# A change to a kernel

A Trainium2 kernel in raw Bass. Each change is traced through the code before it is run; then its result is given, and at the end why.

## The inputs

From the reference program:

~~~python
D_MODEL = 1024
BATCH = 1
SEQ = 1024
DEPTH = 1
CTX_LEN = 256
GRID_W = 64
N_MOD = 6
EPS = 1e-6
GLA_HEADS = 4
GLA_DK = 64
GLA_DV = 128
GLA_LR = 16
GLA_TAU = 16.0
GLA_CHUNK = 64
ML_HEADS = 4
ML_DH = 128
ML_CHUNK = 64
CONV_K = 3
N_GROUPS = 4
EXP_PER_GROUP = 8
N_EXPERTS = N_GROUPS * EXP_PER_GROUP
TOP_K = 2
D_EXPERT = 512
MOE_BLOCK = 128
GLA_QK_W = GLA_HEADS * GLA_DK
GLA_V_W = GLA_HEADS * GLA_DV
ML_W = ML_HEADS * ML_DH
MIX_W = GLA_V_W + ML_W
IN_SPLITS = (GLA_QK_W, GLA_QK_W, GLA_V_W, GLA_V_W, 2 * GLA_LR, 2 * ML_W, ML_W, ML_W, 2 * ML_HEADS, 2 * ML_HEADS)
IN_W = sum(IN_SPLITS)
D_MIX = 1024
HG_HEADS = 4
HG_KDIM = 128
HG_VDIM = 128
HG_WIDTH = HG_HEADS * HG_VDIM
HG_CHUNK = 64
SW_HEADS = 4
SW_HDIM = 64
SW_WIDTH = SW_HEADS * SW_HDIM
SW_PATTERNS = ((128, 1), (512, 4), (2048, 16))
SW_BLOCK = 128
RK_HEADS = 4
RK_HDIM = 64
RK_WIDTH = RK_HEADS * RK_HDIM
RK_DECAY_LORA = 64
RK_AAA_LORA = 64
RK_MV_LORA = 32
RK_GATE_LORA = 128
RK_GN_EPS = 64e-5
D_FF = 2816
def setup_inputs(seed=0):
    out = dict(first_inputs(seed))
    for name, value in second_inputs(seed + 1).items():
        if name != "x":
            out[name + "_2"] = value
    return out
def setup_inputs(seed=0):
    import zlib
    import numpy as np
    out = dict(_drawn_inputs(seed))
    spreads = {}
    factors = {'ml_conv_b': 8.0,
     'ml_i_b': 32.304,
     'ml_norm_g': 3.135,
     'router_group_b': 3.39,
     'router_expert_b': 4.132,
     'norm_mix_g_2': 3.732,
     'norm_ffn_g_2': 14.378,
     'norm_ple_g_2': 200.0,
     'final_norm_g_2': 22.097,
     'hgrn_gnorm_g_2': 25.276,
     'rwkv_w2_2': 8.0,
     'rwkv_a0_2': 4.74,
     'rwkv_a2_2': 4.954,
     'rwkv_k_k_2': 17.669,
     'rwkv_k_a_2': 3.34,
     'rwkv_ln_w_2': 200.0,
     'rwkv_ln_b_2': 200.0,
     'ffn_conv_b_2': 14.155,
     'ple_gate_2': 22.36,
     'p_2': 8.0,
     'ple_proj_2': 8.0}
    for name, (base, spread) in spreads.items():
        noise = np.random.default_rng([zlib.crc32(name.encode()), seed]).standard_normal(out[name].shape)
        drawn = base * np.exp(spread * noise) if base else spread * noise
        out[name] = jnp.asarray(drawn.astype(out[name].dtype))
    for name, factor in factors.items():
        out[name] = (out[name] * factor).astype(out[name].dtype)
    return out
~~~

## The kernel

This version passes the check below. Parts that the changes do not touch are left out, as marked.

~~~python
from contextlib import ExitStack, contextmanager
from dataclasses import dataclass
import math
import numpy as np
import concourse.bass as bass
from concourse import mybir
F32 = mybir.dt.float32
I32 = mybir.dt.int32
F32R = mybir.dt.float32r
ALU = mybir.AluOpType
ACT = mybir.ActivationFunctionType
AX = mybir.AxisListType
P = 128
D = 1024
KT = D // P
T = 1024
NCTX = 256
TALL = NCTX + T
TSCAN = TALL + NCTX
NCH = TALL // P
# ... lines 21 to 24 left out
NE, EPG, NG, DE = 32, 8, 4, 512
BR = 64
NBLK = 2 * T // BR + NE
# ... lines 28 to 57 left out
    mult = one((dist >= 0) & (dist <= 128)) + one((dist >= 0) & (dist % 4 == 0) & (dist <= 512)) \
# ... lines 59 to 61 left out
    last = levels + ("ident", "mean1024", "eps")
# ... lines 63 to 72 left out
    def __init__(self, eng, sem, base=0, n=0):
        self.eng, self.sem, self.base, self.n = eng, sem, base, n
# ... lines 75 to 81 left out
class Core:
    def __init__(self, nc, A, const_at, const, wide, out, stack):
        self.nc, self.A, self.out, self.stack = nc, A, out, stack
# ... lines 85 to 87 left out
    def sb(self, name, shape, dt=F32, stack=None, fill=True, packed=0):
        on = stack or self.stack
        tensor = on.enter_context(self.nc.sbuf_tensor(name, shape, dt))
        odd = -(math.prod(shape[1:]) + packed) % 64
        if odd and fill:
            on.enter_context(self.nc.sbuf_tensor(name + "_fill", [shape[0], odd], dt))
        return tensor
    def ps(self, name, shape, stack, dt=F32):
        return stack.enter_context(self.nc.psum_tensor(name + "_psum", shape, dt))
# ... lines 97 to 103 left out
    def sem(self, name):
        self.held.append(self.nc.alloc_semaphore(name))
        return self.held[-1]
    def dram(self, name, shape, dt=F32):
        self.scratch[name] = self.nc.dram_tensor(name, shape, dt, kind="Internal").ap()
# ... lines 109 to 126 left out
    def __init__(self, K, st, g, NR, homes=None):
        self.K, self.g, self.NR, self.NW = K, g, NR, 512
# ... lines 129 to 137 left out
        self.s_bias, self.s_mm, self.s_ev, self.s_t, self.s_col = (K.sem(f"{name}_{x}") for x in ("bias", "mm", "biased", "turned", "cols"))
# ... lines 139 to 179 left out
    K.const = K.sb("const", [P, K.const_dram.shape[1]], fill=False)
    K.vec_tiles = -(-sum(n for _, n in VECS) // P)
    K.cols = K.sb("cols", [P, K.vec_tiles * P])
    K.modcols = K.sb("modcols", [P, 64])
    K.col_at, at = {}, 0
    for name, n in VECS:
        K.col_at[name] = at
        at += n
def stage_enter(K):
    nc, A = K.nc, K.A
    total = sum(n for _, n in VECS)
    ntile, last = K.vec_tiles, total % P
# ... lines 192 to 196 left out
    with K.stage() as st:
        rows = [K.sb(f"vec_rows{i}", [P, P], stack=st) for i in range(ntile)]
# ... lines 199 to 204 left out
        pt = [K.ps(f"turn_ps{i}", [P, 2, BANK], st) for i in range(NB)]
        s_front, s_rest, s_rows, s_cond, s_tc, s_zero, s_sil, s_vec = (K.sem(f"enter_{x}") for x in ("const", "const_rest", "rows", "cond", "cond_turned", "zero", "silu", "vec_turned"))
        s_x = [K.sem(f"enter_x{i}") for i in range(NX)]
        s_t, s_c, s_sq, s_used, s_ln, s_rt, s_g = (K.sem(f"enter_{x}") for x in ("turned", "copied", "squares", "squares_used", "log", "rstd", "gain"))
# ... lines 209 to 332 left out
def half_norm(K, st, name, src, dst, gain, h, pm, ring=None, rstd=None):
# ... lines 334 to 338 left out
    s_sq, s_used, s_rt, s_n, s_hi, s_lo = (K.sem(f"{name}_{x}") for x in ("sq", "sq_used", "rstd", "normed", "hi", "lo"))
    to = lambda k: sq[k % NB][:] if parts else dst[:, k, :]
# ... lines 341 to 365 left out
def stage_norm(K, name, src, dst, ntok, gain, shift=None, scale=None, requests=None):
    W = min(512, ntok)
    parts = isinstance(dst, tuple)
    with K.stage() as st:
# ... lines 370 to 375 left out
        s_sq, s_used, s_rt, s_n, s_g, s_out, s_hi, s_lo = (
# ... lines 377 to 379 left out
        to = lambda h, k: tmp[k % NB][:] if parts else at(dst, h, k)
# ... lines 381 to 454 left out
def stage_gemm_f(K, name, groups, src, ntok, whole=None, residual=None, gcol=None, ctx=None, beside=None, first=None, following=None):
    npair = sum(g[1] for g in groups) // (2 * P)
    NT = ntok // BANK
    with K.stage() as st:
        U = range(2)
# ... lines 460 to 468 left out
        with K.nc.Block() as block:
            @block.sync
            def _(sp):
# ... lines 472 to 479 left out
                if following is not None:
                    raw, _, _, w = following
# ... lines 482 to 484 left out
            def _(dve):
                flat = residual[:].rearrange("p k t -> p (k t)") if residual is not None else None
                def weights(u, n):
# ... lines 488 to 514 left out
                if following is not None:
                    raw, high, low, w = following
# ... lines 517 to 541 left out
            if residual is None:
                @block.scalar
                def _(act):
                    base, stored = 0, 0
                    for w, ncol, dst, func, scale, with_ctx in groups:
                        n, ndma = (T + NCTX, 2) if with_ctx else (ntok, 1)
                        with act.Fori(0, ncol // (2 * P)) as i:
                            for u in U:
# ... lines 550 to 554 left out
                                rows = bass.ds(i * 2 * P + u * P, P)
# ... lines 556 to 564 left out
def stage_gemm_t(K, name, groups, toks, bufs=2, ready=None, outs=None):
    NB = 4
    with K.stage() as st:
# ... lines 568 to 575 left out
        stored = [0] * NB
# ... lines 577 to 628 left out
def stage_project(K, tiles):
# ... lines 630 to 632 left out
    NT, NH = len(tiles), T // BANK
# ... lines 634 to 636 left out
    with K.stage() as st:
        U = range(2)
        sb = lambda n, shape: K.sb(f"in1_{n}", shape, stack=st, fill=False)
# ... lines 640 to 652 left out
        s_up, s_gst, s_gin, s_lg, s_lb, s_la, s_lf, s_lst, s_cc, s_sum = (K.sem(f"in1_{x}") for x in ("up", "gates_stored", "gates_in", "logits", "biased", "log1p", "logdecay", "decay_stored", "columns_copied", "decay_sums"))
        s_ga, s_gv, s_gv0, s_end, s_chain, s_mp, s_mcol, s_ex, s_col, s_rows = (
# ... lines 655 to 660 left out
        end = [P - 1, 0]
# ... lines 662 to 666 left out
        with nc.Block() as block:
# ... lines 668 to 703 left out
            def _(sp):
                def weights(t):
# ... lines 706 to 785 left out
            def _(dve):
                def weights(t):
# ... lines 788 to 889 left out
            def _(act):
# ... lines 891 to 925 left out
                stored = [0, 0]
# ... lines 927 to 948 left out
def stage_values(K, name, groups, gkT, toks):
# ... lines 950 to 952 left out
    R, W, NB, NR, NC, NK = 16, 64, 4, 3, D // P, 4
# ... lines 954 to 957 left out
    with K.stage() as st:
        U = range(2)
        sb = lambda n, shape: K.sb(f"{name}_{n}", shape, stack=st)
# ... lines 961 to 964 left out
        rows = sb("key_rows", [P, NCH, P])
        pm = [K.ps(f"{name}_ps{i}", [P, BANK], st) for i in range(NB)]
        pt = K.ps(f"{name}_turn", [P, 12, P], st)
        s_w, s_o = [K.sem(f"{name}_w{i}") for i in range(NR)], [K.sem(f"{name}_o{i}") for i in range(NB)]
        s_in, s_cs = ([K.sem(f"{name}_{n}{u}") for u in U] for n in ("conv_in", "conv_stored"))
        s_z, s_wh, s_wl, s_mm, s_ev, s_tap, s_ctx, s_act, s_t, s_tc, s_ts, s_gk = (K.sem(f"{name}_{n}") for n in (
            "zero", "wh", "wl", "mm", "ev", "taps", "ctx_taps", "silu", "turned", "rows", "rows_stored", "gkeys"))
        stored = [0] * NB
        with nc.Block() as block:
# ... lines 974 to 979 left out
            def _(sp):
                def weights(g, ks):
# ... lines 982 to 988 left out
                def image(j):
# ... lines 990 to 995 left out
                    raw = mk[j * P:(j + 1) * P, NCTX:TALL] if j < NK else mq[c, :]
# ... lines 997 to 1043 left out
            def _(act):
                def weights(g):
# ... lines 1046 to 1096 left out
            def _(dve):
                def weights(g):
# ... lines 1099 to 1132 left out
def stage_gla(K):
# ... lines 1134 to 1148 left out
    with K.stage() as st:
# ... lines 1150 to 1167 left out
        arrived = lambda k: sum(loads(m) for m in range(k % NB, k + 1, NB))
# ... lines 1169 to 1350 left out
def stage_mlstm(K):
    nc = K.nc
    qk, vT, kT, rows = K.scratch["mqkF"], K.scratch["vT"], K.scratch["mkT"], K.scratch["ml_rows"]
# ... lines 1354 to 1364 left out
    with K.stage() as st:
# ... lines 1366 to 1384 left out
        arrived = lambda k: sum(loads(m) for m in range(k % NB, k + 1, NB))
# ... lines 1386 to 1389 left out
        with nc.Block() as block:
# ... lines 1391 to 1504 left out
            def _(dve):
# ... lines 1506 to 1517 left out
                for k, (j, d) in enumerate(units):
# ... lines 1519 to 1530 left out
                    end = P - 1 if d == 0 else 0
# ... lines 1532 to 1542 left out
def stage_out(K, name, w, x, tiles, gcol=None, part=None):
    NR, NF, NV, NG, AHEAD = 3, 3, 4, 3, 2
# ... lines 1545 to 1550 left out
    with K.stage() as st:
        U = range(2)
# ... lines 1553 to 1558 left out
        slot = lambda n: n if n < 3 else (n - 3) % 2
        before = lambda n: [m for m in range(n) if slot(m) == slot(n)]
# ... lines 1561 to 1568 left out
        s_wh, s_wl, s_c, s_cd, s_sq, s_mean, s_ln, s_rs, s_st, s_val, s_hi, s_lo = (K.sem(f"{name}_{n}") for n in (
# ... lines 1570 to 1576 left out
        with K.nc.Block() as block:
            @block.sync
            def _(sp):
                def weights(n):
                    if before(n):
                        sp.wait_ge(s_wl, before(n)[-1] + 1)
                    sp.dma_start(wt[slot(n)], w[:, n * P:(n + 1) * P].rearrange("(k p) n -> p k n", p=P)).then_inc(s_w[slot(n)], 16)
# ... lines 1584 to 1614 left out
            def _(act):
                def arrived(i):
                    if i in loaded:
                        n = loaded.index(i)
                        act.wait_ge(s_v[n % NV], 16 * (n // NV + 1))
# ... lines 1620 to 1639 left out
                def high(i):
# ... lines 1641 to 1644 left out
                    act.activation(x[0][:, tiles[i].k, :].bitcast(F32R), final(i), ACT.Copy).then_inc(s_hi, 1)
# ... lines 1646 to 1654 left out
            def _(pe):
# ... lines 1656 to 1674 left out
                def product(n, i, first, last):
                    k = tiles[i].k
                    for h in U:
                        t = slice(h * BANK, (h + 1) * BANK)
                        mm = matmul3(pe, pm[n % NF][:, h, :], (wh[n % NF][:, k, :], wl[n % NF][:, k, :]), (x[0][:, k, t], x[1][:, k, t]),
                                     start=first, stop=last)
                    if last:
# ... lines 1682 to 1704 left out
            def _(dve):
                def weights(n):
                    dve.wait_ge(s_w[slot(n)], 16 * (len(before(n)) + 1))
                    if n >= NF:
                        dve.wait_ge(s_o[n % NF], n // NF)
                    split(dve, wt[slot(n)], wh[n % NF][:], wl[n % NF][:], s_wh, n + 1).then_inc(s_wl, 1)
# ... lines 1711 to 1717 left out
                def finished(i):
# ... lines 1719 to 1721 left out
                    r, step = rank[i], Count(dve, s_st, 0, steps(i))
# ... lines 1723 to 1740 left out
                for n in range(NF):
                    weights(n)
# ... lines 1743 to 1749 left out
                for n in range(N):
                    if n + NF < N:
                        weights(n + NF)
# ... lines 1753 to 1766 left out
def mixer_one(K):
# ... lines 1768 to 1770 left out
    K.mixstack = K.stack.enter_context(ExitStack())
    K.csil = K.sb("cond_silu", [P, 8, 2], stack=K.mixstack, fill=False)
    K.mlcol = K.sb("ml_cols", [P, 3, 2, NCH, 4], stack=K.mixstack, fill=False)
    K.ecol = K.sb("gla_decay_cols", [P, 2 * NCH, 2, 2], stack=K.mixstack, fill=False)
    K.gains = K.sb("n1_gains", [P, 2, KT], stack=K.mixstack, packed=16 + 24 * NCH + 8 * NCH)
    with ExitStack() as norm:
        pair = lambda n, t: tuple(K.sb(f"{n}_{x}", [P, KT, t], stack=norm) for x in ("hi", "lo"))
        K.x, K.ctx = pair("hN", T), pair("ctxN", NCTX)
        rows = norm.enter_context(ExitStack())
        K.ctxF = K.sb("ctxF", [P, KT, NCTX], stack=rows)
# ... lines 1781 to 1787 left out
        stage_project(K, cols(GQ, 256, gq, ACT.Copy, 0.125, False) + cols(GK, 256, gk, ACT.Copy, 1.0, True)
                      + cols(MQK + 512, 512, mk, ACT.Copy, 1.0, True) + cols(MQK, 512, mq, ACT.Copy, 1.0, False)
                      + cols(GG, 512, ggF, ACT.Silu, 1.0, False) + cols(MO, 512, moF, ACT.Sigmoid, 1.0, False))
        rows.close()
# ... lines 1792 to 1794 left out
    K.mixF = K.sb("mixF", [P, KT, T], stack=K.mixstack)
# ... lines 1796 to 1803 left out
def stage_route(K):
    nc, A = K.nc, K.A
    xrows = K.dram("moe_x", [T, D])
    NT, NU = T // P, 2 * T // P
    NL = NG + NE
    NS, FAR = NBLK + 2, 65536.0
    with K.stage() as st:
        sb = lambda n, shape, dt=F32: K.sb(f"route_{n}", shape, dt, stack=st)
        rw, rb, lg = K.route_w, K.route_b, sb("logits", [P, NT, NL])
        lgt = sb("logits_t", [NL, 2, BANK])
        trow = [sb(f"rows{i}", [P, D]) for i in range(NT)]
        gmax, ge, gsum, idx = sb("gmax", [P, NT]), sb("gexp", [P, NT, NG]), sb("gsum", [P, NT]), sb("idx", [P, NT])
        oh4, em, cand = sb("group", [P, NT, NG]), sb("masked", [P, NT, NE]), sb("cand", [P, NT, NE])
        v = sb("top", [P, 2, NT])
        oh, pre = sb("onehot", [P, NU, NE]), sb("prefix", [P, NU, NE])
        cnt, cnti = sb("count", [P, NE]), sb("count_i", [P, NE], I32)
        nb, bend, base = sb("blocks", [P, NE]), sb("blk_end", [P, NE]), sb("base", [P, NE])
        dest, desti, parti = sb("dest", [P, NU]), sb("dest_i", [P, NU], I32), sb("dest_part", [P, 2, NU], I32)
        part = sb("part", [P, 2, NU])
        low, high = sb("low", [P, NU, P]), sb("high", [P, NU, NS])
        past, owner = sb("past", [P, NS, NE]), sb("owner", [P, NS])
        far, wrap, yf, side = sb("far", [P, NS]), sb("wrap", [P, NS]), sb("slot", [P, NS]), sb("side", [P, 1])
        pt = [K.ps(f"route_turn{i}", [P, 2, BANK], st) for i in range(2)]
        pl2 = [K.ps(f"route_logits{h}", [P, BANK], st) for h in range(2)]
        pm = K.ps("route_mix", [P, BANK], st)
        pl = pm[:, 0:NT * NL].rearrange("p (t n) -> p t n", n=NL)
        pc, pv = pm[:, NT * NL:NT * NL + NE], pm[:, NT * NL + NE:NT * NL + NE + NS]
        pr = K.ps("route_rank", [P, NU, NE], st)
        s_lt, s_lc, s_lg, s_t, s_tc, s_step, s_ex, s_oh, s_rank, s_tot, s_hot, s_slot, s_st = (
            K.sem(f"route_{x}") for x in ("logits_t", "logits_copied", "logits", "turned", "copied", "step", "exp", "onehot", "rank",
                                          "count", "hot", "slot", "stored"))
        iota = K.c("iota")
        iota32 = iota[:, 0:NE]
        bc = lambda ap, n: ap.unsqueeze(2).to_broadcast([P, ap.shape[1], n])
        tok = lambda h: slice(64 * h, 64 * h + NL)
        with nc.Block() as block:
            @block.sync
            def _(sp):
                for i in range(NT):
                    sp.wait_ge(s_tc, i + 1)
                    sp.dma_start(xrows[i * P:(i + 1) * P, :], trow[i][:]).then_inc(s_st, 16)
                sp.wait_ge(s_st, 16 * NT)
            @block.tensor
            def _(pe):
                def turn(i):
                    for k in range(KT):
                        mm = pe.transpose(pt[i % 2][:, k // 4, (k % 4) * P:(k % 4 + 1) * P], K.hN[:, k, i * P:(i + 1) * P], K.c("ident"))
                    mm.then_inc(s_t, 1)
                for k in range(KT):
                    for h in range(2):
                        mm = pe.matmul(pl2[h][tok(h), :], rw[:, k, :], K.hN[:, k, h * BANK:(h + 1) * BANK], start=k == 0, stop=k == KT - 1)
                mm.then_inc(s_lt, 1)
                turn(0)
                pe.wait_ge(s_lc, 2)
# ... lines 1858 to 1860 left out
                mm.then_inc(s_lg, 1)
                for i in range(1, NT):
                    if i >= 2:
                        pe.wait_ge(s_tc, i - 1)
                    turn(i)
                pe.wait_ge(s_oh, 2)
                pe.matmul(pr[:].rearrange("p u e -> p (u e)"), K.c("before"), oh[:].rearrange("p u e -> p (u e)"), start=True, stop=False)
                pe.matmul(pr[:].rearrange("p u e -> p (u e)"), K.c("ones"), pre[:].rearrange("p u e -> p (u e)"),
                          start=False, stop=True).then_inc(s_rank, 1)
                pe.matmul(pc, K.c("ones"), pre[:, NU - 1, :], start=True, stop=False)
                pe.matmul(pc, K.c("ones"), oh[:, NU - 1, :], start=False, stop=True).then_inc(s_tot, 1)
                for u in range(NU):
                    if u in (0, NU // 2):
                        pe.wait_ge(s_hot, 2 if u == 0 else 4)
                    mm = pe.matmul(pv, low[:, u, :], high[:, u, :], start=u == 0, stop=u == NU - 1)
                mm.then_inc(s_slot, 1)
            @block.scalar
            def _(act):
                act.preload_act_table_set("exp_and_others")
                act.wait_ge(s_lt, 1)
                act.activation(lgt[:, 1, :], pl2[1][tok(1), :], ACT.Copy).then_inc(s_lc, 1)
                for i in range(NT):
                    act.wait_ge(s_t, i + 1)
                    act.activation(trow[i][:], pt[i % 2][:].rearrange("p a b -> p (a b)"), ACT.Copy).then_inc(s_tc, 1)
                    if i == 0:
                        act.wait_ge(s_step, 3)
                        act.activation(ge[:], ge[:], ACT.Exp).then_inc(s_ex, 1)
                act.wait_ge(s_ex, 2)
                act.activation(v[:, 1, :], v[:, 1, :], ACT.Exp).then_inc(s_ex, 1)
            @block.vector
            def _(dve):
                step = Count(dve, s_step)
# ... lines 1893 to 1899 left out
                dve.wait_ge(s_lt, 1)
                dve.tensor_copy(lgt[:, 0, :], pl2[0][tok(0), :]).then_inc(s_lc, 1)
                dve.wait_ge(s_lg, 1)
# ... lines 1903 to 1914 left out
                for k in range(2):
                    o = oh[:, k * NT:(k + 1) * NT, :]
                    step(dve.tensor_reduce(v[:, k, :], em[:], AX.X, ALU.max))
                    step(dve.tensor_tensor(o, em[:], bc(v[:, k, :], NE), ALU.is_equal))
                    first_of(o, NE, o)
# ... lines 1920 to 1925 left out
                dve.sem_inc(s_oh, 2)
                dve.wait_ge(s_ex, 1)
# ... lines 1928 to 1930 left out
                dve.sem_inc(s_ex, 1)
                dve.wait_ge(s_tot, 1)
# ... lines 1933 to 1937 left out
                step(dve.tensor_tensor_scan(bend[:], K.c("ones")[:, 0:NE], nb[:], 0.0, ALU.mult, ALU.add))
                step(dve.tensor_tensor(base[:], bend[:], nb[:], ALU.subtract))
                step(dve.tensor_scalar(base[:], base[:], float(BR), None, ALU.mult))
                dve.wait_ge(s_rank, 1)
                step(dve.tensor_tensor(pre[:], pr[:], base[:].unsqueeze(1).to_broadcast([P, NU, NE]), ALU.add))
# ... lines 1943 to 1945 left out
                step(dve.tensor_scalar(parti[:, 0, :], desti[:], BR - 1, None, ALU.bitwise_and))
# ... lines 1947 to 1951 left out
                for h in range(2):
                    u = slice(h * NU // 2, (h + 1) * NU // 2)
                    for a in range(2):
                        dve.tensor_tensor(low[:, u, a * BR:(a + 1) * BR], iota[:, 0:BR].unsqueeze(1).to_broadcast([P, NU // 2, BR]),
                                          bc(lo[:, u], BR), ALU.is_equal).then_inc(s_hot, 1)
                dve.wait_ge(s_ex, 3)
                step(dve.tensor_scalar(v[:, 0, :], v[:, 1, :], 1.0, None, ALU.add))
                step(dve.reciprocal(v[:, 0, :], v[:, 0, :]))
                step(dve.tensor_tensor(K.moe_w[:, 0, :], v[:, 0, :], gsum[:], ALU.mult))
                step(dve.tensor_tensor(K.moe_w[:, 1, :], K.moe_w[:, 0, :], v[:, 1, :], ALU.mult))
                step(dve.tensor_tensor(past[:], iota[:, 0:NS].unsqueeze(2).to_broadcast([P, NS, NE]),
                                       bend[:].unsqueeze(1).to_broadcast([P, NS, NE]), ALU.is_ge))
# ... lines 1964 to 1969 stand in the diff
                step(dve.tensor_scalar(far[:], pv, 0.5, FAR, ALU.is_lt, ALU.mult))
                step(dve.scalar_tensor_tensor(yf[:], pv, -1.0, far[:], ALU.add, ALU.add))
                step(dve.tensor_scalar(wrap[:], pv, float(T) + 0.5, -float(T), ALU.is_gt, ALU.mult))
                step(dve.tensor_reduce(side[:], K.c("ident")[:, BR:P], AX.X, ALU.add))
                step(dve.tensor_scalar(far[:], yf[:], 2.0, side[:], ALU.mult, ALU.add))
                step(dve.tensor_copy(K.moe_yi[:], far[:]))
                step(dve.tensor_tensor(yf[:], yf[:], wrap[:], ALU.add))
                step(dve.tensor_scalar(far[:], yf[:], 2.0, side[:], ALU.mult, ALU.add))
                step(dve.tensor_copy(K.moe_xi[:], far[:]))
NCHUNK = KT + DE // P
NEARLY = 13
def request_expert(K, eng, dst, c, e, sem):
    w1, w2 = K.A["expert_w_in"][0].rearrange("e k n -> (e k) n"), K.A["expert_w_out"][0].rearrange("e k n -> (e k) n")
    w = w1[bass.ds(e * D + c * P, P), :] if c < KT else w2[bass.ds(e * DE + (c - KT) * P, P), :]
    eng.dma_start(dst, w).then_inc(sem, 16)
def stage_experts(K):
    nc = K.nc
    HALF = D // 2
    xrows = K.scratch["moe_x"].rearrange("t (a d) -> (t a) d", a=2)
    yb = K.dram("moe_y", [2 * T, D]).rearrange("t (a d) -> (t a) d", a=2)
    KE, FH = DE // P, DE // 2
    UP, DOWN = range(KT), range(KT, NCHUNK)
# ... lines 1992 to 2007 stand in the diff
                                        "y", "y_free", "stored"))
# ... lines 2009 to 2038 stand in the diff
                        following(i * 2 + (u + 2), u, i * 16 + 32)
            @block.gpsimd
            def _(pool):
                def gather(at):
                    pool.indirect_dma_start(xr[:], None, xrows, bass.IndirectOffsetOnAxis(ap=at, axis=0),
                                            bounds_check=2 * T - 1, oob_is_err=False).then_inc(s_x, 16)
                def scatter(at):
                    pool.indirect_dma_start(yb, bass.IndirectOffsetOnAxis(ap=at, axis=0), y[:], None,
                                            bounds_check=4 * T - 1, oob_is_err=False).then_inc(s_st, 16)
# ... lines 2048 to 2050 left out
                n = count(pool)
# ... lines 2052 to 2056 left out
                scatter(K.moe_yi[:, NBLK + 1:NBLK + 2])
                pool.wait_ge(s_t, 1)
                gather(K.moe_xi[:, 1:2])
                gated(0)
                pool.wait_ge(s_t, 2)
                gather(K.moe_xi[:, 2:3])
                with pool.Fori(0, n - 1) as i:
                    gated(i + 1)
                    pool.wait_ge(s_st, i * 16 + 16)
                    pool.sem_inc(s_yfree, 1)
                    pool.wait_ge(s_t, i + 3)
                    pool.tensor_copy(cx[:], K.moe_xi[:, bass.ds(i + 3, 1)]).then_inc(s_at, 1)
                    pool.wait_ge(s_at, i * 2 + 2)
                    pool.sem_inc(s_go, 1)
                    gather(cx[:])
                    pool.tensor_copy(cy[:], K.moe_yi[:, bass.ds(i, 1)]).then_inc(s_at, 1)
                    pool.wait_ge(s_at, i * 2 + 3)
                    pool.wait_ge(s_ye, i + 2)
                    pool.sem_inc(s_go, 1)
                    scatter(cy[:])
                pool.wait_ge(s_st, n * 16)
                pool.sem_inc(s_yfree, 1)
                pool.tensor_copy(cy[:], K.moe_yi[:, bass.ds(n - 1, 1)]).then_inc(s_at, 1)
                pool.wait_ge(s_at, n * 2)
                pool.sem_inc(s_go, 1)
                pool.wait_ge(s_ye, n + 1)
                pool.sem_inc(s_go, 1)
                scatter(cy[:])
                pool.wait_ge(s_st, n * 16 + 16)
                pool.wait_ge(s_x, n * 16 + 32)
            @block.tensor
            def _(pe):
                def turn(b):
                    pe.wait_ge(s_x, b * 16 + 16)
                    for k in range(KT // 2):
                        mm = pe.transpose(pt[:, k, :], xr[:, k * P:(k + 1) * P], K.c("ident"))
                    mm.then_inc(s_t, 1)
                def up(b, e):
                    pe.wait_ge(s_xt, b + 1)
                    for c in UP:
                        pe.wait_ge(s_have[c], e + 1)
                        f = w[:, c, :].rearrange("p (a f) -> p a f", a=2)
                        for j in U:
                            mm = pe.matmul(pu[lanes(j), :, :], xt[:, c % (KT // 2), lanes(c // (KT // 2))], f[:, :, j * FH:(j + 1) * FH],
                                           start=c == 0, stop=c == KT - 1)
                        mm.then_inc(s_used[c], 1)
                def turn_h(b):
                    pe.wait_ge(s_h, b + 1)
# ... lines 2105 to 2116 stand in the diff
                        mm.then_inc(s_used[c], 1)
                n = count(pe)
                turn(0)
                up(0, 0)
# ... lines 2121 to 2132 stand in the diff
                    act.wait_ge(s_t, b + 1)
                    act.activation(xt[:], pt[:], ACT.Copy).then_inc(s_xt, 1)
                def silu(b):
                    act.wait_ge(s_used[KT - 1], b + 1)
                    act.activation(h[:], pu[:, 0, :], ACT.Silu).then_inc(s_up, 1)
                    act.activation(hu[:], pu[:, 1, :], ACT.Copy).then_inc(s_sg, 1)
                def h_copied(b):
                    act.wait_ge(s_ht, b + 1)
                    act.activation(ht[:], ph[:], ACT.Copy).then_inc(s_htc, 1)
                def copy_out(b):
# ... lines 2143 to 2160 stand in the diff
    yb = K.scratch["moe_y"]
    NT, NB, NQ = T // P, 3, 4
    QT = T // NQ
    with K.stage() as st:
        U = range(2)
        sb = lambda n, shape: K.sb(f"comb_{n}", shape, stack=st)
        a = [[sb(f"{k}_{u}", [P, D]) for u in range(NB)] for k in range(2)]
# ... lines 2168 to 2170 left out
        pt = [K.ps(f"comb_ps{u}", [P, 2, 4, P], st) for u in U]
        means_of = [K.ps(f"comb_means{q}", [P, 2, QT], st) for q in range(NQ)]
        s_g = [[K.sem(f"comb_in{k}{u}") for u in range(NB)] for k in range(2)]
        s_m, s_w, s_t, s_h, s_gn, s_sq, s_st, s_ln, s_rt, s_x, s_hi, s_lo = (K.sem(f"comb_{n}") for n in (
# ... lines 2175 to 2177 left out
        with nc.Block() as block:
            @block.sync
            def _(sp):
                for i in range(NT):
                    if i >= NB:
                        sp.wait_ge(s_t, i - NB + 1)
# ... lines 2184 to 2189 left out
            def _(act):
                def weighted(i):
                    act.wait_ge(s_g[1][i % NB], 16 * (i // NB + 1))
                    act.activation(a[1][i % NB][:], a[1][i % NB][:], ACT.Copy, scale=K.moe_w[:, 1, i:i + 1]).then_inc(s_m, 1)
                def squares(q):
                    act.wait_ge(s_h, 2 * q + 2)
                    if q >= 2:
                        act.wait_ge(s_st, q - 1)
                    act.activation(sq[q % 2][:], cols(K.hF, q), ACT.Square).then_inc(s_sq, 1)
                def roots(q):
                    act.wait_ge(s_st, q + 1)
# ... lines 2201 to 2205 left out
                def high(q):
                    act.wait_ge(s_x, 8 * q + 8)
                    act.activation(cols(x[0], q).bitcast(F32R), tmp[q % 2][:], ACT.Copy).then_inc(s_hi, 1)
# ... lines 2209 to 2225 left out
            def _(dve):
# ... lines 2227 to 2231 left out
                def added(i):
                    dve.wait_ge(s_t, i + 1)
                    for k in range(KT):
                        h = K.hF[:, k, i * P:(i + 1) * P]
                        ins = dve.scalar_tensor_tensor(h, pt[i % 2][:, k // 4, k % 4, :], gcol[:, k:k + 1], h, ALU.mult, ALU.add)
# ... lines 2237 to 2270 left out
            def _(pe):
                def turn(i):
# ... lines 2273 to 2276 left out
                    for k in range(KT):
                        mm = pe.transpose(pt[u][:, k // 4, k % 4, :], a[0][i % NB][:, k * P:(k + 1) * P], K.c("ident"))
                    mm.then_inc(s_t, 1)
                def means(q):
# ... lines 2281 to 2288 left out
                    mm.then_inc(s_st, 1)
# ... lines 2290 to 2297 left out
def moe(K):
    mc = K.modcols
    g = lambda n: K.cols[:, K.col_at[n]:K.col_at[n] + 8]
    plan = K.mixer_norm = K.stack.enter_context(ExitStack())
# ... lines 2302 to 2307 stand in the diff
            K.hN = K.sb("hN2", [P, KT, T], stack=norm)
            K.route_w, K.route_b = K.sb("route_w", [P, KT, NG + NE], stack=norm), K.sb("route_b", [P, NG + NE], stack=norm)
            def requests(sp, s_in):
                for n, w, b in ((slice(0, NG), "router_group_w", "router_group_b"), (slice(NG, NG + NE), "router_expert_w", "router_expert_b")):
                    sp.dma_start(K.route_w[:, :, n], K.A[w][0].rearrange("(k p) n -> p k n", p=P)).then_inc(s_in, 16)
                    sp.dma_start(K.route_b[:, n], K.A[b][0].partition_broadcast(P)).then_inc(s_in, 16)
                for c in range(NEARLY):
                    request_expert(K, sp, K.exp_raw[c], c % NCHUNK, c // NCHUNK, s_in)
# ... lines 2316 to 2322 stand in the diff
    stage_combine(K, x, mc[:, 40:48], g("final_norm_g"), g("norm_mix_g_2"))
    return x
HQ, HF_, HI, HG, BQ, BK, BV, CIN = 0, 512, 1024, 1536, 2048, 2304, 2560, 2816
LEVELS = (1, 2, 4, 8, 16, 32, 64)
def stage_hgrn(K):
# ... lines 2328 to 2330 left out
    H, NC, NL = 4, T // P, len(LEVELS)
    NS = NL + 1
    NU = H * NC
    HALF = NC // 2
    with K.stage() as st:
        U = range(2)
        sb = lambda n, shape: K.sb(f"hg_{n}", shape, stack=st)
# ... lines 2338 to 2344 left out
        pt, psu = K.ps("hg_turn", [P, HALF, P], st), K.ps("hg_su", [P, P], st)
        s_x, s_qv, s_st = ([K.sem(f"hg_{n}{u}") for u in U] for n in ("x_in", "qv_in", "stored"))
# ... lines 2347 to 2353 left out
        with nc.Block() as block:
            @block.sync
            def _(sp):
                for h in range(H):
                    w, rows = h % 2, slice(h * P, (h + 1) * P)
                    if h >= 2:
                        sp.wait_ge(s_b, h - 1)
                    sp.dma_start(x[w][:], fF[rows, :]).then_inc(s_x[w], 16)
                    if h >= 2:
                        sp.wait_ge(s_o, NC * (h - 1))
                    sp.dma_start(q[w][:], qF[rows, :]).then_inc(s_qv[w], 16)
                    sp.dma_start(vt[w][:], vT[:, rows].rearrange("(c t) v -> t c v", t=P)).then_inc(s_qv[w], 16)
            @block.gpsimd
            def _(pool):
# ... lines 2368 to 2370 left out
                for h in range(H):
                    for n in U:
                        pool.wait_ge(s_oc, 2 * h + n + 1)
                        pool.dma_start(out[h * P:(h + 1) * P, n * BANK:(n + 1) * BANK], od[n][:]).then_inc(s_st[n], 16)
                for n in U:
                    pool.wait_ge(s_st[n], H * 16)
            @block.scalar
            def _(act):
# ... lines 2379 to 2390 left out
                def keys_turned(h, n):
# ... lines 2392 to 2394 left out
                    act.activation(keT[h % 2][:, n * HALF:(n + 1) * HALF, :], pt[:], ACT.Copy).then_inc(s_ktc, 1)
# ... lines 2396 to 2414 left out
                def copied(h, n):
                    act.wait_ge(s_o, NC * h + HALF * (n + 1))
                    if h:
                        act.wait_ge(s_st[n], 16 * h)
                    act.activation(od[n][:], po[n][:].rearrange("p c t -> p (c t)"), ACT.Copy).then_inc(s_oc, 1)
# ... lines 2420 to 2435 left out
            def _(dve):
# ... lines 2437 to 2447 left out
                def prelude(h, s):
# ... lines 2449 to 2467 left out
                    elif s == 2:
# ... lines 2469 to 2471 left out
                        last = chunks(b[:])[:, :, P - 1:P].to_broadcast([P, NC, P])
                        dve.tensor_tensor(chunks(ke[:]), last, chunks(nb[:]), ALU.add).then_inc(s_kd, 1)
# ... lines 2474 to 2562 left out
def stage_windows(K):
# ... lines 2564 to 2566 left out
    NT = T // P
# ... lines 2568 to 2570 left out
    with K.stage() as st:
        U = range(2)
# ... lines 2573 to 2580 left out
        pt = K.ps("win_t", [P, 2, BANK], st)
        po = [K.ps(f"win_out{u}", [P, BANK], st) for u in U]
        s_zero, s_qk, s_mask, s_v, s_s, s_m, s_x, s_pt, s_pc, s_o, s_r, s_n, s_ft, s_st = (K.sem(f"win_{n}") for n in (
# ... lines 2584 to 2586 left out
        with nc.Block() as block:
            @block.sync
            def _(sp):
# ... lines 2590 to 2596 left out
                for a in U:
                    sp.wait_ge(s_fc[a], 1)
                    sp.dma_start(out[a * P:(a + 1) * P, :], oF[a][:]).then_inc(s_st, 16)
# ... lines 2600 to 2688 left out
def stage_rwkv_prep(K):
    nc, A = K.nc, K.A
    cin = K.scratch["cin"]
    NC, MID = T // RK_CH, RK_CH // 2 - 1
    DECAY = -float(np.exp(-0.5))
    with K.stage() as st:
        sb = lambda n, shape: K.sb(f"rp_{n}", shape, stack=st)
        raw = [sb(f"raw_{n}", [P, T + 1]) for n in ("r", "k", "v", "ranks", "gate")]
# ... lines 2697 to 2704 left out
        s_z, s_w, s_zc, s_in, s_mix, s_low, s_z3, s_sig, s_gc, s_vec, s_kk, s_sq, s_n, s_max, s_rt, s_e, s_bp, s_used, s_out = (
# ... lines 2706 to 2831 left out
def stage_rwkv(K):
    nc = K.nc
    f, y = K.rk, K.rk_y
    HD, NT, NL = 64, T // P, 5
    LV = (2, 4, 8, 16, 32)
    with K.stage() as st:
        sb = lambda n, shape: K.sb(f"rks_{n}", shape, stack=st)
        U = range(3)
# ... lines 2840 to 2849 left out
        s_d, s_fab, s_a, s_ab, s_fk, s_kk, s_t, s_tc, s_xt, s_xi, s_w, s_m, s_xx, s_x, s_kv, s_ra, s_sx, s_sxc, s_mn, s_ms, s_up, s_S, s_z, s_yz, s_y = (
# ... lines 2851 to 3072 left out
def mixer_two(K, x):
    A = K.A
# ... lines 3075 to 3091 left out
    with ExitStack() as mixed:
        K.rk_bonus, K.rk_gate, K.rk_y = (K.sb(f"rk_{n}", [P, 2, T], stack=mixed) for n in ("bonus", "gate", "y"))
# ... lines 3094 to 3098 left out
        rows = lambda n, u: K.scratch[n][u * P:(u + 1) * P, :]
# ... lines 3100 to 3102 left out
def stage_ffn_half(K, x, actT, halo, h, gain, own=None):
    up, down = K.A["ffn_up_2"][0], K.A["ffn_down_2"][0]
    NJ = NFF // P
    tok = slice(h * BANK, (h + 1) * BANK)
    with K.stage() as st:
        U = G = range(2)
# ... lines 3109 to 3121 left out
        with ExitStack() as squares:
            ring = [K.sb(f"up{h}_sq{n}", [P, BANK], stack=squares) for n in range(4)]
# ... lines 3124 to 3130 left out
        with K.nc.Block() as block:
# ... lines 3132 to 3243 left out
            def _(dve):
                def weights(g, n):
# ... lines 3246 to 3304 left out
def stage_embed(K, x):
    nc, A = K.nc, K.A
    NP, NT, NR, NO, NH = 2, T // P, 3, 4, T // BANK
# ... lines 3308 to 3312 left out
    with K.stage() as st:
        U = range(2)
# ... lines 3315 to 3317 left out
        hN, ring = K.sb("out_normed", [P, KT, BANK], stack=st), [K.sb(f"out_sq{i}", [P, BANK], stack=st) for i in range(4)]
        rstd = [K.sb(f"out_rstd{u}", [P, BANK], stack=st) for u in U]
        pg, pp = ([K.ps(f"ple_{n}{u}", [P, BANK], st) for u in U] for n in ("g", "p"))
        pt, pn = [K.ps(f"out_turn{i}", [P, BANK], st) for i in range(NR)], K.ps("out_mean", [P, BANK], st)
# ... lines 3322 to 3324 left out
        s_p, s_t, s_hi, s_src = (K.sem(f"ple_{n}") for n in ("in", "turned", "src_hi", "src"))
# ... lines 3326 to 3331 left out
        with nc.Block() as block:
# ... lines 3333 to 3456 left out
            def _(dve):
                def weights(n):
# ... lines 3459 to 3507 left out
        K = Core(nc, A, const_at, const, wide, out, stack)
        K.hF = K.sb("hF", [P, KT, T])
# ... lines 3510 to 3513 left out
def kernel(**inputs):
# ... lines 3515 to 3519 left out
    for name, a in inputs.items():
        a = np.ascontiguousarray(a)
        if a.size:
            arrays[f"in_{name}"] = a
            A[name] = nc.dram_tensor(f"in_{name}", a.shape, mybir.dt.from_np(a.dtype), kind="ExternalInput").ap()
# ... lines 3525 to 3531 left out
~~~

## The check

Each version is built for the chip and then run in the instruction-level simulator with its race detector on. The run must end, and the outputs must be finite and agree with the reference within bounds. A version can fail by a data race, a semaphore race, a deadlock, NaN or inf, wrong values, a read of memory that it has not written, or a refusal by the build. The simulator fills memory that was never written with NaN and refuses most reads of bytes that still belong to an earlier tile.

## Change 1, to the kernel above

~~~diff
--- before.py
+++ after.py
@@ -1964,6 +1964,8 @@
                 step(dve.tensor_reduce(owner[:], past[:], AX.X, ALU.add))
                 step(dve.tensor_scalar(owner[:], owner[:], float(NE - 1), None, ALU.min))
                 step(dve.tensor_copy(K.blk_of[:], owner[:]))
+                step(dve.tensor_scalar(K.blk_slot[:], K.blk_of[:], 1, None, ALU.bitwise_and))
+                step(dve.tensor_scalar(K.blk_slot[:], K.blk_slot[:], NCHUNK, None, ALU.mult))
                 step(dve.memset(K.blk_at[:], 0))
                 step(dve.tensor_copy(K.blk_at[:, 1:NE + 1], bend[:]))
                 dve.wait_ge(s_slot, 1)
@@ -1992,16 +1994,15 @@
     with K.stage() as st:
         U = range(2)
         sb = lambda n, shape, dt=F32: K.sb(f"exp_{n}", shape, dt, stack=st)
+        ring = sb("w_raw", [P, 2 * NCHUNK, 2 * DE])
         w = sb("w", [P, NCHUNK, 2 * DE])
-        late = sb("w_raw_late", [P, 2 * NCHUNK - NEARLY, 2 * DE])
-        ring = [*K.exp_raw, *(late[:, c, :] for c in range(2 * NCHUNK - NEARLY))]
-        raw = [ring[0:NCHUNK], ring[NCHUNK:2 * NCHUNK]]
         xr, xt = sb("rows", [P, HALF]), sb("x", [P, KT // 2, P])
         h, hu, ht, y = sb("h", [P, FH]), sb("h_up", [P, FH]), sb("h_turned", [P, KE // 2, P]), sb("y", [P, HALF])
         cx, cy = (K.sb(f"exp_{n}", [P, 1], I32, stack=st, fill=False) for n in ("x_at", "y_at"))
         pt, pu, ph, py = (K.ps(f"exp_{n}", [P, *shape], st) for n, shape in (
             ("turn", [KT // 2, P]), ("up", [2, FH]), ("turn_h", [KE // 2, P]), ("down", [BANK])))
         s_raw = [[K.sem(f"exp_w_raw{u}_{c}") for c in range(NCHUNK)] for u in U]
+        s_down = [K.sem(f"exp_w_down{k}") for k in range(KE)]
         s_have, s_used = ([K.sem(f"exp_{n}{c}") for c in range(NCHUNK)] for n in ("w", "w_used"))
         s_at, s_go, s_x, s_t, s_xt, s_up, s_sg, s_h, s_ht, s_htc, s_ye, s_yfree, s_st = (
             K.sem(f"exp_{n}") for n in ("row_numbers", "row_numbers_in", "rows", "turned", "x", "up", "silu", "h", "h_turned", "h_copied",
@@ -2009,30 +2010,46 @@
         lanes = lambda j: slice(j * BR, (j + 1) * BR)
         count = lambda eng: eng.value_load(K.blk_at[0:1, NE:NE + 1], min_val=NE, max_val=NBLK)
         expert = lambda eng, b: eng.value_load(K.blk_of[0:1, bass.ds(b, 1)], min_val=0, max_val=NE - 1)
+        slot = lambda eng, b: eng.value_load(K.blk_slot[0:1, bass.ds(b, 1)], min_val=0, max_val=NCHUNK)
         with nc.Block() as block:
             @block.sync
             def _(sp):
+                def request(u, c, e):
+                    request_expert(K, sp, ring[:, u * NCHUNK + c, :], c, e, s_raw[u][c])
+                def following(i, u):
+                    e = i * 2 + (u + 2)
+                    for c in UP:
+                        sp.wait_ge(s_have[c], i * 2 + (u + 1))
+                        request(u, c, e)
+                    end = sp.value_load(K.blk_at[0:1, bass.ds(i * 2 + (u + 1), 1)], min_val=1, max_val=NBLK)
+                    for c in DOWN:
+                        sp.wait_ge(s_down[c - KT], end)
+                        request(u, c, e)
                 for n in range(NEARLY):
                     sp.sem_inc(s_raw[n // NCHUNK][n % NCHUNK], 16)
                 for n in range(NEARLY, 2 * NCHUNK):
-                    request_expert(K, sp, ring[n], n % NCHUNK, n // NCHUNK, s_raw[n // NCHUNK][n % NCHUNK])
+                    request(n // NCHUNK, n % NCHUNK, n // NCHUNK)
                 with sp.Fori(0, NE // 2 - 1) as i:
                     for u in U:
-                        for c in range(NCHUNK):
-                            sp.wait_ge(s_have[c], i * 2 + (u + 1))
-                            request_expert(K, sp, raw[u][c], c, i * 2 + (u + 2), s_raw[u][c])
+                        following(i, u)
             @block.vector
             def _(dve):
                 def copied(u, c, n):
                     dve.wait_ge(s_raw[u][c], n)
-                    dve.tensor_copy(w[:, c, :], raw[u][c]).then_inc(s_have[c], 1)
+                    dve.tensor_copy(w[:, c, :], ring[:, u * NCHUNK + c, :]).then_inc(s_have[c], 1)
+                def arrived(u, n):
+                    for c in DOWN:
+                        dve.wait_ge(s_raw[u][c], n)
+                        dve.sem_inc(s_have[c], 1)
                 def following(e, u, n):
                     begin = dve.value_load(K.blk_at[0:1, bass.ds(e, 1)], min_val=1, max_val=NBLK)
-                    for c in range(NCHUNK):
+                    for c in UP:
                         dve.wait_ge(s_used[c], begin)
                         copied(u, c, n)
-                for c in range(NCHUNK):
+                    arrived(u, n)
+                for c in UP:
                     copied(0, c, 16)
+                arrived(0, 16)
                 following(1, 1, 16)
                 with dve.Fori(0, NE // 2 - 1) as i:
                     for u in U:
@@ -2105,12 +2122,12 @@
                     for k in range(KE // 2):
                         mm = pe.transpose(ph[:, k, :], h[:, k * P:(k + 1) * P], K.c("ident"))
                     mm.then_inc(s_ht, 1)
-                def down(b, e):
+                def down(b):
                     pe.wait_ge(s_htc, b + 1)
                     pe.wait_ge(s_ye, b + 1)
                     for c in DOWN:
                         k = c - KT
-                        pe.wait_ge(s_have[c], e + 1)
+                        pe.wait_ge(s_down[k], b + 1)
                         for j in U:
                             mm = pe.matmul(py[lanes(j), :], ht[:, k % (KE // 2), lanes(k // (KE // 2))], w[:, c, j * HALF:(j + 1) * HALF],
                                            start=k == 0, stop=k == KE - 1)
@@ -2121,12 +2138,11 @@
                 turn(1)
                 turn_h(0)
                 with pe.Fori(0, n - 1) as i:
-                    last, this = expert(pe, i), expert(pe, i + 1)
-                    up(i + 1, this)
+                    up(i + 1, expert(pe, i + 1))
                     turn(i + 2)
-                    down(i, last)
+                    down(i)
                     turn_h(i + 1)
-                down(n - 1, NE - 1)
+                down(n - 1)
             @block.scalar
             def _(act):
                 def turned(b):
@@ -2143,18 +2159,28 @@
                     act.wait_ge(s_used[NCHUNK - 1], b + 1)
                     act.wait_ge(s_yfree, b + 1)
                     act.activation(y[:], py[:], ACT.Copy).then_inc(s_ye, 1)
+                def down_weights(b, e, r):
+                    for k in range(KE):
+                        act.wait_ge(s_have[KT + k], e + 1)
+                        act.wait_ge(s_used[KT + k], b)
+                        act.activation(w[:, KT + k, :], ring[:, bass.ds(r + (KT + k), 1), :].rearrange("p o n -> p (o n)"), ACT.Copy).then_inc(s_down[k], 1)
                 act.preload_act_table_set("silu_and_others")
                 n = count(act)
                 act.sem_inc(s_ye, 1)
                 turned(0)
+                for k in range(KE):
+                    act.wait_ge(s_have[KT + k], 1)
+                    act.activation(w[:, KT + k, :], ring[:, KT + k, :], ACT.Copy).then_inc(s_down[k], 1)
                 silu(0)
                 turned(1)
                 h_copied(0)
                 with act.Fori(0, n - 1) as i:
+                    e, r = expert(act, i + 1), slot(act, i + 1)
                     silu(i + 1)
                     turned(i + 2)
                     copy_out(i)
                     h_copied(i + 1)
+                    down_weights(i + 1, e, r)
                 copy_out(n - 1)
 def stage_combine(K, x, gcol, g1, g2):
     nc = K.nc
@@ -2302,6 +2328,7 @@
     K.moe_w = K.sb("moe_w", [P, 2, T // P], stack=plan)
     K.moe_xi, K.moe_yi = (K.sb(f"moe_{x}_rows", [P, NBLK + 2], I32, stack=plan) for x in "xy")
     K.blk_at, K.blk_of = K.sb("blk_at", [P, NE + 1], I32, stack=plan), K.sb("blk_of", [P, NBLK + 2], I32, stack=plan)
+    K.blk_slot = K.sb("blk_slot", [P, NBLK + 2], I32, stack=plan)
     with ExitStack() as weights:
         K.exp_raw = [K.sb(f"exp_w_raw{c}", [P, 2 * DE], stack=weights)[:] for c in range(NEARLY)]
         with ExitStack() as norm:
@@ -2316,7 +2343,7 @@
                 sp.wait_ge(s_in, 16 * (4 + NEARLY))
             stage_norm(K, "n2", K.hF, K.hN, T, g("norm2_g"), shift=mc[:, 24:32], scale=mc[:, 32:40], requests=requests)
             stage_route(K)
-        stage_experts(K)
+    stage_experts(K)
     x = tuple(K.sb(f"hN3_{n}", [P, KT, T], stack=K.mixer_norm) for n in ("hi", "lo"))
     K.root1 = K.sb("root1", [P, T], stack=K.mixer_norm)
     K.in2_raw = [K.sb(f"in2_w{u}", [P, KT, P], stack=K.mixer_norm) for u in range(2)]
~~~

### Trace

1. The diff, hunk by hunk.
 - Route: two I32 vector ops write the new `K.blk_slot` = (blk_of & 1) * 12.
 - Experts buffers: `late` and the list `ring` over `K.exp_raw` become one tile `ring` [P, 24, 1024]. Four semaphores `s_down` are added.
 - Sync queue: `request` writes into `ring`. Reloads of chunks 8..11 wait on `s_down` instead of `s_have`.
 - Vector queue: only chunks 0..7 are copied. Chunks 8..11 get a bare `sem_inc(s_have[c], 1)`.
 - PE: `down` waits on `s_down[k]` and drops its expert register.
 - Scalar queue: `down_weights` copies chunks 8..11 into `w` once per block.
 - moe: `blk_slot` is allocated on `plan`, and `stage_experts(K)` moves out of `with ExitStack() as weights`.

2. blk_slot. NCHUNK = 8 + 4 = 12, so the values are 0 or 12. Both ops sit in `step`, like their neighbours. `K.blk_of` is I32, and the printed code already uses an I32 `bitwise_and` on `desti`. The product is at most 12, far below the 2^24 limit that the Trainium skill's Vector engine page gives for integers in fp32. All 66 columns are written by the whole-tile op. Expert 5 gives 5 & 1 = 1, so 12, which matches u = 1. The operands and values hold.

3. Is the ACT operand legal? `ring[:, bass.ds(r + (KT + k), 1), :]` has indices 8..11 or 20..23, inside 24. It keeps the partition as dim 0 and runs over 1024 contiguous elements, SBUF to SBUF. Copy is in every activation set, by the ScalarE page. The destination is F32, as before. Nothing is wrong here.

4. Does the `s_down` protocol hold? The scalar prologue increments each `s_down[k]` once for block 0, after `s_have >= 1`. `down(0)` waits for 1. Trip i = 0: `down_weights(1, e, r)` waits `s_have >= e + 1` and `s_used[KT + k] >= 1`, which `down(0)` posts. `s_down` then becomes 2, and `down(1)` in trip 1 waits for 2. Middle trip i = 30: `s_used >= 31` after `down(30)`, `s_down` becomes 32, and `down(31)` waits for 32. Last trip i = n - 2: block n - 1 is copied, and `down(n - 1)` waits for n. The reads of `w` are ordered after the ACT copy, and overwrites after the matmul's own increment. Only ACT increments `s_down`.

5. Can sync overwrite a chunk that ACT still needs? `end = blk_at[2i + u + 1]` is the number of blocks through expert 2i + u. With experts 0 and 1 owning blocks 0..1 and 2, i = 0, u = 0 gives end = 2: both copies of expert 0 are complete, and expert 2 may land in slot 0. For i = 14, u = 1, end = blk_at[30], and expert 31 goes into slot 1. The wait is on ACT completions, so the write-after-read is ordered.

6. Do the waits form a cycle? PE per trip: up(i+1), turn(i+2), down(i), turn_h(i+1). ACT per trip: silu(i+1), turned(i+2), copy_out(i), h_copied(i+1), down_weights(i+1). down(i) needs `s_htc` and `s_down` of block i, both from the prior trip or the prologue, plus `s_ye >= i + 1`, from the initial inc or copy_out(i-1). silu needs up(i+1), which PE issues first. h_copied(i+1) needs turn_h(i+1), behind down(i). down_weights(i+1) needs expert e's `s_have`. Vector posts it after the eight UP copies, which up(i+1) of the same expert needs too, and after `s_raw` of the DOWN chunks. Those loads wait only for expert e - 2's copies, which are earlier blocks. Sync's requests for expert e - 1's DOWN chunks wait on e - 3. No cycle appears.

7. Counts of `s_raw` and `s_have`. Arrivals 16, then i * 16 + 32 up to 256 at i = 14, for each u. Sync sends one request per chunk, so 16 each. `s_have` ends at 32 for all chunks. `arrived` waits on `s_raw[u][c]` before `sem_inc`, so ACT's later read is ordered after the DMA through vector's own wait. The bare increment carries no engine result, hence the sequencer-versus-engine completion warning does not bite. The counts agree.

8. Space. Before: 13 + 11 chunks of 4 KiB = 96 KiB. After: 24 chunks, also 96 KiB. Only `blk_slot` is added: 66 words plus a fill of 62, 512 bytes. The growth is small, and the full total rests on lines left out.

9. Who writes ring chunks 0..12 before their first read? The early loads are still `request_expert(K, sp, K.exp_raw[c], ...)` for c in range(13), issued in `requests` during `stage_norm`. They write the tiles `exp_w_raw0` .. `exp_w_raw12`, which live on `weights`. Since `stage_experts(K)` is now dedented out of `with ExitStack() as weights`, those tiles are released before `ring = sb("w_raw", ...)` is created. In the stage, sync only does `sp.sem_inc(s_raw[n // NCHUNK][n % NCHUNK], 16)` for n = 0..12 and starts its DMAs at n = 13. So no instruction writes ring[:, 0..12, :] under the name `exp_w_raw`.

10. Could the bytes be the right ones anyway? `weights` was entered directly after `blk_slot`, each chunk is 1024 words with no fill, and `w_raw` is the first printed tile of the stage. With a stack allocator, ring chunk c would lie exactly over the old `exp_w_raw{c}`, and nothing printed between would overwrite them. By value the result would be right. The check, however, refuses most reads of bytes that still belong to an earlier tile, and these bytes were last written as the earlier tiles. If the address differed, they would be stale or NaN as well. Either way the read is not covered by a write to the new tile.

11. First meeting. Vector runs `copied(0, 0, 16)`: `s_raw[0][0]` is 16 from the sem_inc alone, then `tensor_copy(w[:, 0, :], ring[:, 0, :])` reads chunk 0. The same applies to chunks 1..7, to ACT's prologue copies of chunks 8..11, and to chunk 12 in `following(1, 1, 16)`. In the old version `ring[0]` was `K.exp_raw[0]` itself, still alive, so the name and owner matched.

12. Weighing. The semaphores, counts, slots and operands of the new path hold in steps 2 to 8. The one fault is the read of 13 chunks through a new tile whose bytes were written through released tiles. It occurs on every schedule, at the first vector copy of the stage. What could save the version is only an ownership rule keyed by address alone, under which the coinciding bytes would be accepted. The forecast is a refused read of another tile's data.

Verdict before the run: it reads memory that it has not written, or goes out of bounds (chance of passing: 30 in 100).

### Result

The version read memory that it had not written, or went out of bounds.

~~~text
RuntimeError: Attempt to read data for sbuf tensor exp_w_raw (id: 306) accessed memory that's potentially conflicting with
  - exp_w_raw0 (line 90, 
~~~

## Trying a fix

Steps 9 to 11 found it: the reader `exp_w_raw` is `ring`, the conflicting `exp_w_raw0` its released predecessor; the message is cut there. Both parities' DOWN chunks need one early tile, 8 + 5 = 13 chunks. Reserving all 24 early would likely exceed SBUF during routing.

~~~diff
--- before.py
+++ after.py
@@ -1966,5 +1966,5 @@
                 step(dve.tensor_copy(K.blk_of[:], owner[:]))
                 step(dve.tensor_scalar(K.blk_slot[:], K.blk_of[:], 1, None, ALU.bitwise_and))
-                step(dve.tensor_scalar(K.blk_slot[:], K.blk_slot[:], NCHUNK, None, ALU.mult))
+                step(dve.tensor_scalar(K.blk_slot[:], K.blk_slot[:], DE // P, None, ALU.mult))
                 step(dve.memset(K.blk_at[:], 0))
                 step(dve.tensor_copy(K.blk_at[:, 1:NE + 1], bend[:]))
@@ -1981,4 +1981,5 @@
 NCHUNK = KT + DE // P
 NEARLY = 13
+EARLY = (*range(NEARLY - 2 * (DE // P)), *range(KT, NCHUNK), *range(NCHUNK + KT, 2 * NCHUNK))
 def request_expert(K, eng, dst, c, e, sem):
     w1, w2 = K.A["expert_w_in"][0].rearrange("e k n -> (e k) n"), K.A["expert_w_out"][0].rearrange("e k n -> (e k) n")
@@ -1995,6 +1996,8 @@
         U = range(2)
         sb = lambda n, shape, dt=F32: K.sb(f"exp_{n}", shape, dt, stack=st)
-        ring = sb("w_raw", [P, 2 * NCHUNK, 2 * DE])
         w = sb("w", [P, NCHUNK, 2 * DE])
+        late = sb("w_raw_late", [P, 2 * NCHUNK - NEARLY, 2 * DE])
+        ups = [*K.exp_raw, *(late[:, c, :] for c in range(2 * NCHUNK - NEARLY))]
+        raw = [[*ups[u * KT:(u + 1) * KT], *(K.exp_down[:, u * KE + k, :] for k in range(KE))] for u in U]
         xr, xt = sb("rows", [P, HALF]), sb("x", [P, KT // 2, P])
         h, hu, ht, y = sb("h", [P, FH]), sb("h_up", [P, FH]), sb("h_turned", [P, KE // 2, P]), sb("y", [P, HALF])
@@ -2011,10 +2014,10 @@
         count = lambda eng: eng.value_load(K.blk_at[0:1, NE:NE + 1], min_val=NE, max_val=NBLK)
         expert = lambda eng, b: eng.value_load(K.blk_of[0:1, bass.ds(b, 1)], min_val=0, max_val=NE - 1)
-        slot = lambda eng, b: eng.value_load(K.blk_slot[0:1, bass.ds(b, 1)], min_val=0, max_val=NCHUNK)
+        slot = lambda eng, b: eng.value_load(K.blk_slot[0:1, bass.ds(b, 1)], min_val=0, max_val=KE)
         with nc.Block() as block:
             @block.sync
             def _(sp):
                 def request(u, c, e):
-                    request_expert(K, sp, ring[:, u * NCHUNK + c, :], c, e, s_raw[u][c])
+                    request_expert(K, sp, raw[u][c], c, e, s_raw[u][c])
                 def following(i, u):
                     e = i * 2 + (u + 2)
@@ -2026,8 +2029,9 @@
                         sp.wait_ge(s_down[c - KT], end)
                         request(u, c, e)
-                for n in range(NEARLY):
+                for n in EARLY:
                     sp.sem_inc(s_raw[n // NCHUNK][n % NCHUNK], 16)
-                for n in range(NEARLY, 2 * NCHUNK):
-                    request(n // NCHUNK, n % NCHUNK, n // NCHUNK)
+                for n in range(2 * NCHUNK):
+                    if n not in EARLY:
+                        request(n // NCHUNK, n % NCHUNK, n // NCHUNK)
                 with sp.Fori(0, NE // 2 - 1) as i:
                     for u in U:
@@ -2037,5 +2041,5 @@
                 def copied(u, c, n):
                     dve.wait_ge(s_raw[u][c], n)
-                    dve.tensor_copy(w[:, c, :], ring[:, u * NCHUNK + c, :]).then_inc(s_have[c], 1)
+                    dve.tensor_copy(w[:, c, :], raw[u][c]).then_inc(s_have[c], 1)
                 def arrived(u, n):
                     for c in DOWN:
@@ -2164,5 +2168,5 @@
                         act.wait_ge(s_have[KT + k], e + 1)
                         act.wait_ge(s_used[KT + k], b)
-                        act.activation(w[:, KT + k, :], ring[:, bass.ds(r + (KT + k), 1), :].rearrange("p o n -> p (o n)"), ACT.Copy).then_inc(s_down[k], 1)
+                        act.activation(w[:, KT + k, :], K.exp_down[:, bass.ds(r + k, 1), :].rearrange("p o n -> p (o n)"), ACT.Copy).then_inc(s_down[k], 1)
                 act.preload_act_table_set("silu_and_others")
                 n = count(act)
@@ -2171,5 +2175,5 @@
                 for k in range(KE):
                     act.wait_ge(s_have[KT + k], 1)
-                    act.activation(w[:, KT + k, :], ring[:, KT + k, :], ACT.Copy).then_inc(s_down[k], 1)
+                    act.activation(w[:, KT + k, :], raw[0][KT + k], ACT.Copy).then_inc(s_down[k], 1)
                 silu(0)
                 turned(1)
@@ -2331,5 +2335,6 @@
     K.blk_slot = K.sb("blk_slot", [P, NBLK + 2], I32, stack=plan)
     with ExitStack() as weights:
-        K.exp_raw = [K.sb(f"exp_w_raw{c}", [P, 2 * DE], stack=weights)[:] for c in range(NEARLY)]
+        K.exp_down = K.sb("exp_w_raw_down", [P, 2 * (DE // P), 2 * DE], stack=weights)
+        K.exp_raw = [K.sb(f"exp_w_raw{c}", [P, 2 * DE], stack=weights)[:] for c in range(NEARLY - 2 * (DE // P))]
         with ExitStack() as norm:
             K.hN = K.sb("hN2", [P, KT, T], stack=norm)
@@ -2339,10 +2344,12 @@
                     sp.dma_start(K.route_w[:, :, n], K.A[w][0].rearrange("(k p) n -> p k n", p=P)).then_inc(s_in, 16)
                     sp.dma_start(K.route_b[:, n], K.A[b][0].partition_broadcast(P)).then_inc(s_in, 16)
-                for c in range(NEARLY):
-                    request_expert(K, sp, K.exp_raw[c], c % NCHUNK, c // NCHUNK, s_in)
+                for n in EARLY:
+                    u, c = n // NCHUNK, n % NCHUNK
+                    dst = K.exp_raw[n] if c < KT else K.exp_down[:, u * (DE // P) + c - KT, :]
+                    request_expert(K, sp, dst, c, u, s_in)
                 sp.wait_ge(s_in, 16 * (4 + NEARLY))
             stage_norm(K, "n2", K.hF, K.hN, T, g("norm2_g"), shift=mc[:, 24:32], scale=mc[:, 32:40], requests=requests)
             stage_route(K)
-    stage_experts(K)
+        stage_experts(K)
     x = tuple(K.sb(f"hN3_{n}", [P, KT, T], stack=K.mixer_norm) for n in ("hi", "lo"))
     K.root1 = K.sb("root1", [P, T], stack=K.mixer_norm)
~~~

All 13 early chunks are now read through the tiles their DMAs wrote, which stay alive through the stage. Early space remains 13 chunks and the stage total 24; the early request count is unchanged. Scalar indices run from 0 to 7, matching `blk_slot` values 0 and 4. The main risk is a second fault in the `s_down` path, which the first refusal hid; recounted orderings support it, so passing is likely. Chance of passing: 85 in 100.

The patched version passed the check.

The run confirms that reading each early chunk through the live tile its load wrote removes the refusal, and that the `s_down` path passes; it was not run on a chip. The patch cures the fault. It gives up the single `ring`, and chunks 5 to 7 of expert 0 and chunk 0 of expert 1 now load inside the stage. The exact SBUF total with 24 early chunks rests on left-out lines. No hunk was tested alone.

## Why change 1 failed

The rule is the check's: most reads of bytes that still belong to an earlier tile, made through a new tile that has not yet written them, are refused. Before the change, the list `[*K.exp_raw, ...]`, used inside `weights`, kept the early loads and their readers on the same live tiles.

On a chip, likely only the checker objects: 13 contiguous 4 KiB tiles would lie where `ring` begins. The allocator is not printed, and no chip run is given (not run).

The trace in hindsight. The forecast was right. Step 9 decided it, with step 11 naming the first read. Step 7 is partly false: "Sync sends one request per chunk, so 16 each". For the 13 early chunks this stage's sync sends 15 requests plus one `sem_inc` of 16, the first load being in `requests`; the total of 16 × 16 = 256 still holds. The message settles that the two tiles overlap, as step 10 supposed from an allocator that is not printed, and closes the doubt in step 12 about an ownership rule keyed by address alone. Step 9's "no instruction writes ring[:, 0..12, :]" holds only up to the first reads: sync's `following` later requests the same chunks into `ring` for experts 2 and up. The patched version keeps the waits and increments that steps 4 to 6 traced, and its pass agrees with them; its `blk_slot` is 0 or 4 in place of 0 or 12.

To carry over. When a change merges prefetched buffers into one new tile or moves the consumer out of the `with` that owns them, check that the prefetch writes the very tile that is read and that it is still open; a bare `sem_inc` standing for an arrived load writes nothing.
